# A change to a kernel

A Trainium2 kernel in raw Bass for eight cores. Each change is traced through the code before it is run; then its result is given, and at the end why.

## The inputs

From the reference program:

~~~python
D_MODEL = 1024
BATCH = 1
SEQ = 1024
DEPTH = 1
DEC_BATCH = 1
DEC_SEQ = 64
PAST_LEN = 1024
CHUNK = 64
HEAD_DIM = 64
N_HEADS = (D_MODEL // 2) // HEAD_DIM
ATT_DIM = N_HEADS * HEAD_DIM
CONV_DIM = D_MODEL // 2
CONV_W = 3
MIX_DIM = ATT_DIM + CONV_DIM
IN_DIM = 4 * ATT_DIM + N_HEADS + 4 * CONV_DIM
SPLIT_POINTS = (ATT_DIM, 2 * ATT_DIM, 3 * ATT_DIM, 4 * ATT_DIM, 4 * ATT_DIM + N_HEADS,
                4 * ATT_DIM + N_HEADS + CONV_DIM, 4 * ATT_DIM + N_HEADS + 2 * CONV_DIM,
                4 * ATT_DIM + N_HEADS + 3 * CONV_DIM)
Q_BLOCK = 128
ATTN_SCALE = HEAD_DIM ** -0.5
EPS = 1e-6
NEG = -1e30
kernel_name = "fox_shortconv_parallel_hybrid_step"
_drawn_inputs = setup_inputs
def setup_inputs(seed: int = 0) -> dict:
    key = jax.random.key(seed)
    ks = jax.random.split(key, 16)
    f32 = jnp.float32
    x_prompt = jax.random.normal(ks[0], (BATCH, SEQ, D_MODEL), f32)
    x_sample = jax.random.normal(ks[1], (DEC_BATCH, DEC_SEQ, D_MODEL), f32)
    cache_k = jax.random.normal(ks[2], (DEPTH, DEC_BATCH, PAST_LEN, N_HEADS, HEAD_DIM), f32)
    cache_v = jax.random.normal(ks[3], (DEPTH, DEC_BATCH, PAST_LEN, N_HEADS, HEAD_DIM), f32)
    cache_logf = jax.nn.log_sigmoid(3.0 + jax.random.normal(ks[4], (DEPTH, DEC_BATCH, PAST_LEN, N_HEADS), f32))
    state_conv = 0.5 * jax.random.normal(ks[5], (DEPTH, DEC_BATCH, CONV_W - 1, CONV_DIM), f32)
    norm_g = 1.0 + 0.01 * jax.random.normal(ks[6], (DEPTH, D_MODEL), f32)
    w_in = jax.random.normal(ks[7], (DEPTH, D_MODEL, IN_DIM), f32) * D_MODEL ** -0.5
    b_f = jax.random.uniform(ks[8], (DEPTH, N_HEADS), f32, minval=1.0, maxval=6.0)
    q_norm_g = 1.0 + 0.01 * jax.random.normal(ks[9], (DEPTH, HEAD_DIM), f32)
    k_norm_g = 1.0 + 0.01 * jax.random.normal(ks[10], (DEPTH, HEAD_DIM), f32)
    conv_w = jax.random.normal(ks[11], (DEPTH, CONV_W, CONV_DIM), f32) * CONV_W ** -0.5
    att_out_g = 1.0 + 0.01 * jax.random.normal(ks[12], (DEPTH, ATT_DIM), f32)
    conv_out_g = 1.0 + 0.01 * jax.random.normal(ks[13], (DEPTH, CONV_DIM), f32)
    w_out = jax.random.normal(ks[14], (DEPTH, MIX_DIM, D_MODEL), f32) * (0.5 * MIX_DIM ** -0.5)
    return {"x_prompt": x_prompt, "x_sample": x_sample, "cache_k": cache_k, "cache_v": cache_v,
            "cache_logf": cache_logf, "state_conv": state_conv, "norm_g": norm_g, "w_in": w_in,
            "b_f": b_f, "q_norm_g": q_norm_g, "k_norm_g": k_norm_g, "conv_w": conv_w,
            "att_out_g": att_out_g, "conv_out_g": conv_out_g, "w_out": w_out}
def setup_inputs(seed=0):
    import zlib
    import numpy as np
    out = dict(_drawn_inputs(seed))
    spreads = {}
    factors = {'cache_logf': 27.115,
     'state_conv': 9.285,
     'norm_g': 3.817,
     'q_norm_g': 8.0,
     'k_norm_g': 5.107,
     'att_out_g': 64.0,
     'conv_out_g': 64.0}
    for name, (base, spread) in spreads.items():
        noise = np.random.default_rng([zlib.crc32(name.encode()), seed]).standard_normal(out[name].shape)
        drawn = base * np.exp(spread * noise) if base else spread * noise
        out[name] = __import__('jax').numpy.asarray(drawn.astype(out[name].dtype))
    for name, factor in factors.items():
        out[name] = (out[name] * factor).astype(out[name].dtype)
    return out
~~~

## The kernel

This version passes the check below. Parts that the changes do not touch are left out, as marked.

~~~python
from contextlib import ExitStack
import concourse.bass as bass
from concourse import mybir
ALU = mybir.AluOpType
ACT = mybir.ActivationFunctionType
AX = mybir.AxisListType.X
F32 = mybir.dt.float32
F32R = mybir.dt.float32r
BF16 = mybir.dt.bfloat16
NCORES = 8
P = 128
DM = 1024
KD = DM // P
NH = 8
HD = 64
AD = NH * HD
CD = 512
CJ = CD // P
SEQ = 1024
NS = 64
QS = 10
PAST = 1024
PB = SEQ // P
OWN = PB - 1
NT = PB
NEW = PB
NB = 2 * PB + 1
EPS = 1e-6
HALO = 2
YC = P + QS
# ... lines 31 to 33 left out
KVF = 2 * AD + NH
CHUNKS = [(0, 320), (320, 640), (640, KVF)]
# ... lines 36 to 41 left out
NOUT = DM // P
OUT_ITEMS = [("z", 0), ("z", 1), ("z", 2), ("z", 3), ("a", 0), ("a", 1), ("a", 2), ("a", 3)]
SMALL = {}
for _name, _n in (("gx", KD), ("gq", 1), ("gk", 1), ("gk_row", HD), ("ga_g", CJ), ("gc_g", CJ), ("tap", CJ * 3), ("past", CJ * 2),
                  ("b_bc", NH), ("vis", NB), ("bias", NB)):
    SMALL[_name] = (sum(n for _, n in SMALL.values()), _n)
NSMALL = sum(n for _, n in SMALL.values())
TILES = list(range(PB))
# ... lines 50 to 61 stand in the diff
    with ctx:
        LIMIT = 229368
        def region(first, end=LIMIT):
            spot = [first]
            def put(name, shape, dt):
                size = 2 if dt == BF16 else 4
                for n in shape[1:]:
                    size *= n
                t = nc.alloc_sbuf_tensor_at(name, shape, dt, offset=spot[0])
                spot[0] += (size + 31) // 32 * 32
                assert spot[0] <= end, (name, spot[0], end)
                return t
            return put, spot
        put, spot = region(16512)
        squares_f = put("squares_f", [P, 2 * P], F32)
        ident, upto_f = squares_f[:, 0:P], squares_f[:, P:2 * P]
# ... lines 78 to 86 left out
        gx, gq, gk, gk_row, ga_g, gc_g, tap, past, b_bc, vis, bias = (small_f[:, c0:c0 + n] for c0, n in SMALL.values())
# ... lines 88 to 107 left out
        rden = put("rden", [P, NH + 1], F32)
        ho = put("ho", [P, KD, OC], F32)
        r_own = put("r_own", [P, OC], F32)
        own_at = spot[0]
        scratch = put("scratch", [P, KD * OC], F32)
        own_sq = scratch[:, :].rearrange("p (k n) -> p k n", k=KD)
        q_f = scratch[:, 0:CJ * YC].rearrange("p (j n) -> p j n", j=CJ)
        q_sq = scratch[:, CJ * YC:2 * CJ * YC].rearrange("p (j n) -> p j n", j=CJ)
        gates, _ = region(own_at, spot[0])
        gc = gates("gc", [P, CJ, YC], F32)
        ga = gates("ga", [P, CJ, YC], F32)
        z_at = spot[0]
        z = put("z", [P, CJ, YC], F32)
        masks_f = region(z_at, spot[0])[0]("masks_f", [P, MASKS], F32)
        z_inv = put("z_inv", [P, YC], F32)
        conv_at = spot[0]
        z_sq = put("z_sq", [P, CJ, YC], F32)
        conv, _ = region(conv_at, spot[0])
# ... lines 126 to 128 left out
        a_sq = region(conv_at, spot[0])[0]("a_sq", [P, CJ, YC], F32)
# ... lines 130 to 134 left out
        v_at = spot[0]
        v_sb = put("v_sb", [P, NT, AD], F32)
        k_fresh = region(v_at + K_NEW_IN * AD * 4, v_at + PB * AD * 4)[0]("k_fresh", [NS, AD], F32)
        keys_at = spot[0]
        k_sq = put("k_sq", [P, AD], F32)
        kn = put("kn", [P, 2, AD], F32)
        keys_end = spot[0]
# ... lines 142 to 148 stand in the diff
        put, spot = region(first)
        x_at = first + 2 * KD * KVF * 4
        w_hi = put("w_hi", [P, KD, KVF], F32R)
# ... lines 152 to 158 stand in the diff
        sel = put("sel", [P, NH, P], F32R)
        neg_ct = put("neg_ct", [P, NB * P], F32R)
        sums_at = spot[0]
        total = put("total", [P, NB, NH], F32)
        before = put("before", [P, NB, NH], F32)
# ... lines 164 to 166 left out
        sums_end = spot[0]
        pt_s = put("pt_s", [P, PB + 1, P], F32)
        prob = put("prob", [P, 2, SEQ], F32)
        pt = put("pt", [P, 2, PB, 2, P], F32)
        assert spot[0] <= x_at + KD * 2 * P * 4
# ... lines 172 to 176 left out
        assert spot[0] <= x_at + KD * 2 * P * 4
        put, spot = region(x_at + KD * 2 * P * 4)
        ckt = put("ckt", [P, CJ, PAST], F32)
        y_out = put("y_out", [P, NOUT, YC], F32)
        put, _ = region(sums_at, sums_end)
        y_sum = put("y_sum", [P, 3, YC], F32)
        ps = ctx.enter_context(nc.psum_tensor("ps", [P, 8, 512], F32))
        sem = lambda name: ctx.enter_context(nc.semaphore(name))
        consts_loaded = sem("consts_loaded")
        small_loaded = sem("small_loaded")
        x_first_loaded = [sem("x_first_loaded_0"), sem("x_first_loaded_1")]
# ... lines 188 to 194 stand in the diff
        cache_lf_loaded = sem("cache_lf_loaded")
        residual_loaded = sem("residual_loaded")
        k_stored = sem("k_stored")
        v_stored = sem("v_stored")
        lf_stored = sem("lf_stored")
# ... lines 200 to 203 left out
        dve_chain = sem("dve_chain")
# ... lines 205 to 214 left out
        w_low_made = sem("w_low_made")
# ... lines 216 to 231 left out
        own_normed = sem("own_normed")
# ... lines 233 to 244 left out
        z_normed = sem("z_normed")
        gates_made = sem("gates_made")
        z_gated = sem("z_gated")
# ... lines 248 to 259 left out
        den_inverted = sem("den_inverted")
        p_turned = sem("p_turned")
        p_taken_dve = sem("p_taken_dve")
        p_taken_act = sem("p_taken_act")
# ... lines 264 to 269 left out
        weighed = sem("weighed")
        att_put = sem("att_put")
# ... lines 272 to 290 left out
        def slot(b):
            return (b + RAW) % SLOTS
        def block(b):
            i = slot(b)
            return w_raw[:, i, 0:KD * P] if i < RAW else ring[:, i - RAW, :]
        def out_block(branch, n):
            return NOWN + OUT_ITEMS.index((branch, n // 2))
        def block_ready(b):
            return block_loaded[slot(b)], 16 * ((b + RAW) // SLOTS + (slot(b) >= RAW))
        def block_used(b):
            if b < NOWN:
                return block_made, b + 1
            branch, m = OUT_ITEMS[b - NOWN]
            return (out_z_made if branch == "z" else out_a_made), 2 * m + 2
        def own_cols(kind):
# ... lines 306 to 312 stand in the diff
        def x_raw(p):
            return (xr1 if p == 1 else xr0)[:, :].rearrange("p (k n) -> p k n", n=P)
        C_GROUPS = [(0, 4, True), (4, 8, True), (8, 12, False), (12, 16, True), (16, 17, False)]
        S_BANK = 5
        def c_taken(g):
# ... lines 318 to 320 left out
        def c_turned_at(g):
            s0, s1, _ = C_GROUPS[g]
# ... lines 323 to 326 left out
        def _(sp):
# ... lines 328 to 330 left out
                    sp.wait_ge(x_low_made, p if p > 2 else 1)
                sp.dma_start(x_raw(p), x_tiles[t]).then_inc(x_loaded[p % 2], 16)
            def load_x_part(p, k0, k1, loaded):
                sp.dma_start(x_raw(p)[:, k0:k1, :], x_tiles[TILES[p]][:, k0:k1, :]).then_inc(loaded, 16)
            def load_xt(p):
# ... lines 336 to 353 stand in the diff
                sp.dma_start(block(b), w_blocks[b]).then_inc(block_loaded[i], 16)
            sp.dma_start(small_f[:, :], small).then_inc(small_loaded, 16)
            load_w(0)
            load_x_part(0, 0, XK, x_first_loaded[0])
            load_x_part(1, 0, XK, x_first_loaded[1])
            load_w(1)
            load_x_part(0, XK, KD, x_loaded[0])
# ... lines 361 to 382 stand in the diff
                load_x(p + 1)
                load_block(3 * p)
                load_xt(p + 1)
                load_block(3 * p + 1)
# ... lines 387 to 391 left out
            for b in range(3 * LAST - 1, NOWN):
                load_block(b)
# ... lines 394 to 399 left out
            for b in range(NOWN, NOWN + 2):
                load_block(b)
            sp.wait_ge(chunk_made, 3 * NT)
            sp.dma_start(cv[:, :, :], cached_v).then_inc(cache_v_loaded, 16)
            load_block(NOWN + 2)
# ... lines 405 to 408 left out
            load_block(NOWN + 3)
# ... lines 410 to 415 left out
            for b in range(NOWN + 4, NOWN + NOUT):
                load_block(b)
            for j in range(0, NOUT, 2):
                sp.wait_ge(y_made, min(j + 2, NOUT - 1))
                if j + 2 == NOUT:
# ... lines 421 to 426 left out
            sp.wait_ge(y_stored, 16 * NOUT // 2)
        @program.scalar
        def _(act):
            def x_high(p):
                act.wait_ge(x_loaded[p % 2], 16 * (p // 2 + 1))
                if p >= 2:
                    act.wait_ge(chunk_made, 3 * (p - 1))
                k0 = XK if p < 2 else 0
                act.copy(x_view(p)[:, k0:KD, 0, :], x_raw(p)[:, k0:KD, :]).then_inc(x_high_made, 1)
            def x_first(p):
# ... lines 437 to 444 stand in the diff
                act.wait_ge(xt_loaded, 16 * (p + 1))
                act.activation(xt[:, :], xt[:, :], ACT.Square, accum_out=x_ss[:, t:t + 1]).then_inc(x_squared, 1)
                act.wait_ge(x_squared, p + 1)
                act.activation(x_rms[:, t:t + 1], x_ss[:, t:t + 1], ACT.Sqrt, scale=1.0 / DM, bias=eps_c[:, :]).then_inc(x_rooted, 1)
            def chunk_ready(p, c):
                act.wait_ge(chunk_made, chunks_made(p, c))
            def chunk_view(p, c):
                c0, c1 = CHUNKS[c]
                return ps[:, chunk_bank(p, c), 0:c1 - c0]
# ... lines 454 to 458 left out
            def square_b(p):
# ... lines 460 to 466 left out
                act.activation(v_sb[:, t, 0:V_B], bank[:, K_B:K_B + V_B], ACT.Copy, scale=x_inv[:, t:t + 1])
            def k_root(p):
# ... lines 469 to 471 left out
                act.activation(k_rms[:, t, :], k_ss[:, t, :], ACT.Sqrt, scale=1.0 / HD, bias=k_eps[:, t:t + 1]).then_inc(k_rooted, 1)
            def take_vf(p):
# ... lines 474 to 477 left out
                act.activation(v_sb[:, t, V_B:AD], bank[:, 0:V_C], ACT.Copy, scale=x_inv[:, t:t + 1])
                act.activation(fx[:, t, :], bank[:, V_C:V_C + NH], ACT.Copy, scale=x_inv[:, t:t + 1]).then_inc(vf_taken, 1)
            def kt_high(p):
# ... lines 481 to 483 left out
                if p == 0:
                    act.activation(kt_new[:, :, :], bank[:, :, 0:NS], ACT.Copy, scale=gk[:, :])
                for odd, (r, _) in enumerate(HALVES):
                    ins = act.copy(kt[r, odd:NH:2, t * P:(t + 1) * P], bank[r])
                ins.then_inc(kt_high_made, 1)
# ... lines 489 to 491 left out
            w_high(0, 0, W_FIRST)
            x_first(0)
            w_high(0, W_FIRST, KVF)
            x_first(1)
            w_high(1)
            x_high(0)
# ... lines 498 to 518 stand in the diff
            take_vf(1)
            tok(2)
            for p in range(2, LAST):
                if p > 2:
                    x_high(p + 1)
                square_a(p)
                if p == 4:
                    act.wait_ge(q_summed, 2)
                    for n in range(2):
                        act.activation(q_sq[:, 2 * n:2 * n + 2, :], ps[:, 6 + n, 0:2 * YC].rearrange("p (j n) -> p j n", n=YC), ACT.Sqrt,
                                       scale=1.0 / HD, bias=eps_c[:, :]).then_inc(q_rooted, 1)
# ... lines 530 to 538 left out
                tok(p + 1)
# ... lines 540 to 543 left out
                if p == 5:
                    act.wait_ge(q_scaled, 1)
                    for odd, (r, other) in enumerate(HALVES):
                        for to in (r, other):
                            ins = act.copy(qp_hi[to, odd:NH:2, :], q_f[r, :, 0:P])
                    ins.then_inc(q_high_made, 1)
# ... lines 550 to 560 left out
            act.activation(z_inv[:, :], ps[:, 7, 0:YC], ACT.Sqrt, scale=1.0 / CD, bias=eps_c[:, :]).then_inc(z_rooted, 1)
# ... lines 562 to 565 left out
            def take_c(g):
                s0, s1, _ = C_GROUPS[g]
# ... lines 568 to 581 left out
            def p_second(i):
                act.wait_ge(p_turned, 2 * i + 4)
                if i >= 4:
                    act.wait_ge(weighed, i // 2 - 1)
                act.copy(pt[:, i // 2 % 2, CJ:PB, i % 2, :], ps[:, 6, :].rearrange("p (b n) -> p b n", n=P)).then_inc(p_taken_act, 1)
            def att_high(j):
                act.wait_ge(att_put, j + 1)
# ... lines 589 to 592 left out
            act.activation(ga[:, :, :], ga[:, :, :], ACT.Silu).then_inc(gates_made, 1)
            act.activation(gc[:, :, :], gc[:, :, :], ACT.Silu).then_inc(gates_made, 1)
# ... lines 595 to 598 left out
            act.copy(pt_s[0:NS, NEW, :], ps[0:NS, 6, 0:P]).then_inc(p_taken_act, 1)
            soft(1)
            p_second(0)
            for i in range(2, NH):
                soft(i)
                if i == 2:
                    act.wait_ge(sample_weighed, 1)
                    act.wait_ge(sample_den_made, 1)
                    act.activation(o_s[:, :], ps[:, 2, 0:P], ACT.Copy, scale=rden[:, NH:NH + 1]).then_inc(o_taken, 1)
# ... lines 608 to 617 left out
            act.activation(a_inv[:, :], ps[:, 6, 0:YC], ACT.Sqrt, scale=1.0 / AD, bias=eps_c[:, :]).then_inc(a_rooted, 1)
        @program.gpsimd
        def _(pool):
# ... lines 621 to 626 left out
            pool.memset(head_ones[0:HD, 0:HD], 1.0).then_inc(pads_made, 1)
            pool.memset(head_ones[HD:P, HD:P], 1.0).then_inc(pads_made, 1)
            pool.wait_ge(pads_made, 7)
            pool.wait_ge(own_squared, 1)
            for n, half in enumerate((CJ, 2, 1)):
# ... lines 632 to 644 left out
            for n in range(NOUT - 1):
# ... lines 646 to 649 left out
        def _(dve):
            done = [0]
            def link(ins):
                done[0] += 1
                ins.then_inc(dve_chain, 1)
                dve.wait_ge(dve_chain, done[0])
            def x_low(p):
                dve.wait_ge(x_high_made, p + 1)
                v = x_view(p)
                ks = slice(XK if p < 2 else 0, KD)
                dve.tensor_tensor(v[:, ks, 1, :], x_raw(p)[:, ks, :], v[:, ks, 0, :].bitcast(F32), ALU.subtract).then_inc(x_low_made, 1)
            def x_first(p):
                dve.wait_ge(x_first_high, p + 1)
                v = x_view(p)
                dve.tensor_tensor(v[:, 0:XK, 1, :], x_raw(p)[:, 0:XK, :], v[:, 0:XK, 0, :].bitcast(F32), ALU.subtract).then_inc(x_first_low, 1)
# ... lines 665 to 671 stand in the diff
                dve.wait_ge(x_rooted, p + 1)
                dve.tensor_scalar(k_eps[:, t:t + 1], x_ss[:, t:t + 1], EPS / DM, EPS * EPS, ALU.mult, ALU.add)
                dve.reciprocal(x_inv[:, t:t + 1], x_rms[:, t:t + 1]).then_inc(x_inverted, 1)
            def k_sum(p):
                t = TILES[p]
                dve.wait_ge(k_squared, p + 1)
                dve.tensor_reduce(k_ss[:, t, :], k_sq[:, :].rearrange("p (h d) -> p h d", h=NH), AX, ALU.add).then_inc(k_summed, 1)
            def k_norm(p):
                t = TILES[p]
                heads = lambda a: a.rearrange("p (h d) -> p h d", d=HD)
# ... lines 682 to 685 left out
                na = K_A // HD
                for c, (h0, h1) in enumerate(((0, na), (na, NH))):
                    src = ps[:, chunk_bank(p, c), 0:(h1 - h0) * HD]
                    dve.tensor_tensor(heads(kn[:, p % 2, h0 * HD:h1 * HD]), heads(src),
                                      k_inv[:, t, h0:h1].unsqueeze(2).to_broadcast([P, h1 - h0, HD]), ALU.mult).then_inc(k_taken, 1)
                if t in (0, OWN):
# ... lines 692 to 694 left out
                    dve.tensor_tensor(heads(out[:, :]), heads(kn[0:r, p % 2, :]),
                                      gk_row[0:r, :].unsqueeze(1).to_broadcast([r, NH, HD]), ALU.mult).then_inc(k_gained, 1)
            def kt_low(p):
# ... lines 698 to 701 left out
                for odd, (r, other) in enumerate(HALVES):
                    ins = dve.tensor_tensor(kt[other, odd:NH:2, cols], bank[r], kt[r, odd:NH:2, cols].bitcast(F32), ALU.subtract)
                ins.then_inc(kt_low_made, 1)
            def take_block(b):
# ... lines 706 to 709 left out
                if kind in "qag":
                    to = {"q": q_f, "a": ga, "g": gc}[kind]
# ... lines 712 to 715 left out
                if kind == "h":
                    for to, c0, n in ((0, 0, HALO + P), (HALO + P, HALO + YC, HALO), (UC - QS + HALO, HALO + P, QS)):
                        ins = dve.tensor_tensor(u_sb[:, to:to + n], got[:, c0:c0 + n], c_sb[:, c0:c0 + n], ALU.mult)
                    ins.then_inc(block_taken, 1)
# ... lines 720 to 724 left out
                    link(dve.tensor_scalar(y_cv[:, :], u_sb[:, 0:UC], tap[:, j, 0:1], None, ALU.mult))
                    for n in (1, 2):
                        link(dve.scalar_tensor_tensor(out=y_cv[:, :], in0=u_sb[:, n:n + UC], scalar=tap[:, j, n:n + 1],
                                                      in1=y_cv[:, :], op0=ALU.mult, op1=ALU.add))
                if kind == "B":
# ... lines 730 to 741 stand in the diff
                link(dve.reciprocal(q_sq, q_sq))
                link(dve.tensor_tensor(q_f, q_f, q_sq, ALU.mult))
                for j in range(CJ):
                    for half in range(2):
                        r = slice(half * HD, (half + 1) * HD)
                        ins = dve.tensor_scalar(qs[r, j, half * QS:(half + 1) * QS], q_f[r, j, S0:YC], gq_new[r, :], None, ALU.mult)
                ins.then_inc(q_ready, 1)
                dve.tensor_scalar(q_f[:, :, 0:P], q_f[:, :, 0:P], gq_prompt[:, :], None, ALU.mult).then_inc(q_scaled, 1)
            dve.memset(eps_c[:, :], EPS).then_inc(consts_made, 1)
            dve.wait_ge(small_loaded, 16)
            w_lower(0, 0, W_FIRST)
            x_first(0)
            w_lower(0, W_FIRST, KVF)
            x_first(1)
            w_lower(1)
            x_low(0)
            w_lower(2)
            x_low(1)
# ... lines 760 to 775 stand in the diff
            dve.tensor_copy(mask_s_b[:, :], masks_f[:, P:P + NS])
            dve.tensor_copy(sel_s[:, :], masks_f[:, P + NS:MASKS]).then_inc(consts_made, 1)
# ... lines 778 to 783 stand in the diff
            take_block(1)
            tok(2)
            for p in range(2, LAST):
                b = OWN_AT[p][0]
                if p == 2:
# ... lines 789 to 794 left out
                else:
                    x_low(p + 1)
                    if p == 6:
                        dve.wait_ge(q_high_made, 1)
                        dve.wait_ge(pads_made, 7)
                        for odd, (r, _) in enumerate(HALVES):
                            ins = dve.tensor_tensor(qp_lo[r, odd:NH:2, :], q_f[r, :, 0:P], qp_hi[r, odd:NH:2, :].bitcast(F32),
                                                    ALU.subtract)
                        ins.then_inc(q_ready, 1)
# ... lines 804 to 808 left out
                tok(p + 1)
# ... lines 810 to 813 left out
            link(dve.tensor_tensor(fx[:, :, :], fx[:, :, :], b_bc[:, :].unsqueeze(1).to_broadcast([P, NT, NH]), ALU.add))
            link(dve.tensor_scalar(f2[:, :, :], fx[:, :, :], -1.0, None, ALU.mult))
# ... lines 816 to 820 left out
            dve.tensor_tensor(z[:, :, :], z[:, :, :], z_inv[:, :].unsqueeze(1).to_broadcast([P, CJ, YC]), ALU.mult).then_inc(z_normed, 1)
# ... lines 822 to 827 left out
            link(dve.tensor_tensor(f4[:, :, :], f4[:, :, :], f1[:, :, :], ALU.mult))
            link(dve.tensor_tensor(f3[:, :, :], f3[:, :, :], f4[:, :, :], ALU.add))
            dve.wait_ge(pads_made, 3)
            dve.scalar_tensor_tensor(out=lf[:, 0:PB, :], in0=fx[:, 0:PB, :], scalar=0.0, in1=f3[:, 0:PB, :], op0=ALU.min, op1=ALU.subtract)
# ... lines 832 to 838 left out
            link(dve.tensor_tensor(total[:, :, :], ps[:, 7, n:2 * n].rearrange("p (b h) -> p b h", h=NH),
                                   vis[:, :].unsqueeze(2).to_broadcast([P, NB, NH]), ALU.mult))
            link(dve.memset(before[:, 0:NEW + 2:NEW + 1, :], 0.0))
            for b in range(1, PB):
# ... lines 843 to 846 left out
            link(dve.tensor_tensor(before[:, :, :], before[:, :, :], bias[:, :].unsqueeze(2).to_broadcast([P, NB, NH]), ALU.subtract))
            link(dve.scalar_tensor_tensor(out=neg_c[:, :, :], in0=ps[:, 7, 0:n].rearrange("p (b h) -> p b h", h=NH), scalar=-1.0,
                                          in1=before[:, :, :], op0=ALU.mult, op1=ALU.subtract))
# ... lines 850 to 853 left out
            for half in range(2):
                first_of = sel_s[:, half * QS:P:QUAD].bitcast(F32)
                ins = dve.tensor_copy(sel[:, half:NH:2, :], first_of.unsqueeze(2).to_broadcast([P, CJ, P]))
            ins.then_inc(sel_made, 1)
            take_block(22)
            take_block(23)
            def take_c(g):
                s0, s1, _ = C_GROUPS[g]
# ... lines 862 to 868 left out
            def top(i):
                dve.wait_ge(scored, i + 2)
                s = score_bank(i)
                dve.tensor_reduce(neg_max[:, i:i + 1], ps[:, s:s + 2, :].rearrange("p b n -> p (b n)"), AX,
                                  ALU.max, negate=True).then_inc(max_made, 1)
            def invert_den(i):
                dve.wait_ge(exp_made, i + 2)
                dve.reciprocal(rden[:, i:i + 1], den[:, i:i + 1]).then_inc(den_inverted, 1)
            def p_first(i):
                dve.wait_ge(p_turned, 2 * i + 3)
                if i >= 4:
                    dve.wait_ge(weighed, i // 2 - 1)
                dve.tensor_copy(pt[:, i // 2 % 2, 0:CJ, i % 2, :], ps[:, 5, :].rearrange("p (b n) -> p b n", n=P)).then_inc(p_taken_dve, 1)
            def put_att(j):
                c0 = j % 2 * P
                dve.wait_ge(weighed, j + 1)
                link(dve.tensor_copy(rden_b[:, :], ps[:, 7, 2 * P + c0:3 * P + c0]))
                dve.tensor_tensor(att_t[:, j, 0:P], ps[:, 7, c0:c0 + P], rden_b[:, :], ALU.mult).then_inc(att_put, 1)
                dve.wait_ge(att_put, j + 1)
                dve.scalar_tensor_tensor(out=att_g[:, j, :], in0=att_t[:, j, :], scalar=ga_g[:, j:j + 1], in1=ga[:, j, :],
                                         op0=ALU.mult, op1=ALU.mult).then_inc(att_gated, 1)
            def put_z(n):
                dve.wait_ge(out_z_made, n + 1)
                dve.tensor_tensor(y_out[:, n, :], ps[:, Z_BANKS[n], 0:YC], y_out[:, n, :], ALU.add).then_inc(out_z_put, 1)
            take_c(3)
            take_c(0)
# ... lines 895 to 912 stand in the diff
                        r = slice(half * HD, (half + 1) * HD)
# ... lines 914 to 938 stand in the diff
            def finish(n):
                dve.wait_ge(out_a_made, n + 1)
                if n < NOUT - 1:
                    if n >= 3:
                        dve.wait_ge(y_made, n - 2)
                    dve.tensor_tensor(y_sum[:, n % 3, :], ps[:, A_BANKS[n], 0:YC], a_inv[:, :], ALU.mult).then_inc(y_normed, 1)
                else:
                    dve.wait_ge(y_made, n - 2)
                    link(dve.tensor_tensor(y_sum[:, n % 3, :], ps[:, A_BANKS[n], 0:YC], a_inv[:, :], ALU.mult))
                    dve.tensor_tensor(y_out[:, n, :], y_out[:, n, :], y_sum[:, n % 3, :], ALU.add).then_inc(y_last_made, 1)
            for n in range(NOUT):
                finish(n)
        @program.tensor
        def _(pe):
# ... lines 953 to 956 left out
            def chunk(p, c, k):
                c0, c1 = CHUNKS[c]
                x = x_view(p)
                w = slice(c0, c1)
                return product(ps[:, chunk_bank(p, c), 0:c1 - c0], x[:, k, 0, :], x[:, k, 1, :], w_hi[:, k, w], w_lo[:, k, w],
                               k == 0, k == KD - 1)
            def chunk_whole(p, c):
# ... lines 964 to 968 left out
                for k in range(KD):
                    m = chunk(p, c, k)
                m.then_inc(chunk_made, 1)
            def turn_k(p):
# ... lines 973 to 978 left out
                for j in range(CJ):
                    m = pe.transpose(ps[:, 5, j * P:(j + 1) * P], kn[:, p % 2, j * P:(j + 1) * P], ident)
                m.then_inc(k_turned, 1)
            def own_block(b):
                w = block(b).rearrange("p (k n) -> p k n", k=KD)
# ... lines 984 to 986 left out
                for k in range(KD):
                    m = pe.matmul(out, w[:, k, :], ho[:, k, cols], start=k == 0, stop=k == KD - 1)
                m.then_inc(block_made, 1)
            def own(b):
                if b == 0:
                    pe.wait_ge(own_normed, 1)
                elif b in (2, 3):
                    pe.wait_ge(k_taken, 4)
                elif b >= 4:
# ... lines 996 to 998 left out
            for n in range(WARM):
                pe.matmul(ps[:, 7, 0:P], ones_f[:, :], ones_f[:, :], start=True, stop=True)
            for k in range(KD):
                if k:
                    pe.wait_ge(w_low_made, k + 1)
                else:
                    pe.wait_ge(w_first_low, 1)
                for p in range(2):
                    if k == 0:
                        pe.wait_ge(x_first_low, p + 1)
                    elif k == XK:
                        pe.wait_ge(x_low_made, p + 1)
                    for c in range(3):
                        if k == 0 and p == 0 and c == 1:
                            pe.wait_ge(w_low_made, 1)
# ... lines 1014 to 1020 stand in the diff
            own(1)
            for p in range(2, LAST):
                b = OWN_AT[p][0]
                pe.wait_ge(x_low_made, p + 1)
                chunk_whole(p, 0)
# ... lines 1026 to 1060 left out
            def turn_c():
                turned = lambda s: neg_c2[:, s, :, :].rearrange("p h n -> p (h n)")
                pe.transpose(ps[0:2 * NH, 1, 0:P], turned(NB - 1), ident).then_inc(c_turned, 1)
                for n in range(CJ):
                    for g in range(CJ):
                        m = pe.matmul(ps[QUAD * g:QUAD * g + 2 * NH, 0, n * P:(n + 1) * P], turned(CJ * g + n), ident, start=True, stop=True)
# ... lines 1067 to 1072 left out
            pe.wait_ge(kt_low_made, PB)
# ... lines 1074 to 1078 left out
            def score_sample():
                for g in (4, 2, 3):
                    pe.wait_ge(*c_taken(g))
                for half in range(2):
                    c0 = (NEW + 1) * P + half * 512
                    pe.matmul(ps[:, S_BANK + half, :], sel_s[:, :], neg_ct[:, c0:c0 + 512], start=False, stop=True, skip_group_check=True)
# ... lines 1085 to 1089 left out
            def score(i):
                if i == 0:
                    pe.wait_ge(sel_made, 1)
                    pe.wait_ge(q_ready, 2)
                    pe.wait_ge(kt_low_made, PB)
                    pe.wait_ge(*c_taken(0))
                    pe.wait_ge(*c_taken(1))
                elif i == 1:
# ... lines 1098 to 1108 left out
            def turn_p(i):
                pe.wait_ge(exp_made, i + 2)
                for g in range(2):
                    if g:
                        pe.wait_ge(p_taken_act, i + 1)
                    elif i:
                        pe.wait_ge(p_taken_dve, i)
                    for n in range(CJ):
                        b = CJ * g + n
                        m = pe.transpose(ps[:, 5 + g, n * P:(n + 1) * P], prob[:, i % 2, b * P:(b + 1) * P], ident)
                    m.then_inc(p_turned, 1)
            def turn_sample():
                pe.wait_ge(exp_made, 1)
                for b in range(PB):
                    m = pe.transpose(ps[:, 2 if b < CJ else 7, b % CJ * P:(b % CJ + 1) * P], p_s[:, b * P:(b + 1) * P], ident)
                m.then_inc(p_turned, 1)
                pe.transpose(ps[0:NS, 6, 0:P], p_s[:, PAST:PAST + NS], ident).then_inc(p_turned, 1)
            def weigh_sample(part):
                pe.wait_ge(sample_p_taken, part + 1)
                if part == 0:
                    pe.wait_ge(cache_v_loaded, 16)
                for b in range(CJ * part, CJ * part + CJ):
                    for j in range(CJ):
                        rows_j = slice(j * QUAD, (j + 1) * QUAD)
                        pe.matmul(ps[rows_j, 2, 0:P], pt_s[:, b, rows_j], cv[:, b, j * P:(j + 1) * P], start=b == 0, stop=False)
                if part:
                    pe.wait_ge(p_taken_act, 1)
                    for j in range(CJ):
# ... lines 1137 to 1161 stand in the diff
                w = block(b).rearrange("p (i k n) -> p i k n", i=2, k=CJ)
                if k0 == 0:
                    pe.wait_ge(*block_ready(b))
                for k in range(k0, k1):
                    if branch == "a":
                        pe.wait_ge(att_gated, k + 1)
                    m = pe.matmul(ps[:, bank, 0:YC], w[:, n % 2, k, :], src[:, k, :], start=k == 0, stop=k == CJ - 1)
                if k1 == CJ:
                    m.then_inc(out_z_made if branch == "z" else out_a_made, 1)
            def out_z(n):
                bank = Z_BANKS[n]
                if n == 0:
                    pe.wait_ge(z_gated, 1)
                    pe.wait_ge(sample_put, 1)
                if bank == 2:
                    last = max([m for m in range(n) if Z_BANKS[m] == bank], default=-1)
                    if last >= 0:
                        pe.wait_ge(out_z_put, last + 1)
                else:
                    pe.wait_ge(exp_made, NH + 1 if bank == 3 else NH)
                project("z", n, bank, 0, CJ)
            def out_a_bank(n):
# ... lines 1184 to 1186 left out
                elif bank in Z_BANKS:
                    pe.wait_ge(out_z_put, max(m for m in range(NOUT) if Z_BANKS[m] == bank) + 1)
                elif bank == 5:
                    pe.wait_ge(p_taken_dve, NH)
                else:
                    pe.wait_ge(exp_made, NH + 1)
            score_sample()
# ... lines 1194 to 1201 stand in the diff
                    weigh_sample(1)
# ... lines 1203 to 1221 stand in the diff
                project("a", n, A_BANKS[n], 0, CJ - 1)
            pe.wait_ge(a_folded, CJ - 1)
            pe.wait_ge(p_taken_act, NH + 1)
            pe.matmul(ps[:, 6, 0:YC], ones_f[:, :], a_sq[:, 0, :], start=True, stop=True).then_inc(a_summed, 1)
            for n in range(EARLY):
                project("a", n, A_BANKS[n], CJ - 1, CJ)
            for n in range(EARLY, NOUT):
# ... lines 1229 to 1231 left out
_OUTS = [("y_t", (P, NOUT, YC)), ("k_own", (P, AD)), ("v_own", (P, AD)), ("lf_own", (P, NH)), ("k_new", (NS, AD)),
         ("v_new", (NS, AD)), ("lf_new", (NS, NH)), ("last_u", (P, CJ, 4))]
def kernel(**inputs):
# ... lines 1235 to 1241 left out
    def by_row_block(m):
        return np.ascontiguousarray(m.reshape(KD, P, -1).transpose(1, 0, 2))
# ... lines 1244 to 1246 left out
    outs = [by_row_block(a["w_out"][0][:, j * P:(j + 1) * P]) for j in range(NOUT)]
    for branch, m in OUT_ITEMS:
        rows = slice(CJ, KD) if branch == "z" else slice(0, CJ)
# ... lines 1250 to 1252 left out
    shared = {
        "w_kvf": by_row_block(np.concatenate([w[:, AD:3 * AD], w[:, f0:f0 + NH]], axis=1)),
        "w_blocks": np.stack(blocks).reshape(NOWN + NOUT, P, KD * P),
        "cached_kt": a["cache_k"][0, 0].reshape(PAST, CJ, P).transpose(2, 1, 0),
        "cached_v": a["cache_v"][0, 0].reshape(PB, P, AD).transpose(1, 0, 2),
        "cached_lf": a["cache_logf"][0, 0].reshape(PB, P, NH).transpose(1, 0, 2),
        "squares": np.concatenate([np.eye(P, dtype=np.float32), (q[:, None] <= q[None, :]).astype(np.float32)], axis=1),
    }
    gains = {
        "gx": a["norm_g"][0].reshape(KD, P).T, "gq": np.tile(a["q_norm_g"][0], 2)[:, None], "gk": np.tile(a["k_norm_g"][0], 2)[:, None],
        "gk_row": np.broadcast_to(a["k_norm_g"], (P, HD)), "ga_g": by_channel(a["att_out_g"])[:, :, 0],
        "gc_g": by_channel(a["conv_out_g"])[:, :, 0], "tap": by_channel(a["conv_w"][0]), "b_bc": np.broadcast_to(a["b_f"], (P, NH)),
# ... lines 1265 to 1275 left out
    for c in range(NCORES):
        tile_0 = x[0:P] if c == last_core else fresh
        order = [b for b in range(PB - 1) if b != c][c == last_core:] + [c]
# ... lines 1279 to 1289 left out
        seen = np.array([c == last_core] + [b <= c for b in order] + [True] * (NB - PB))
# ... lines 1291 to 1295 left out
        after = np.arange(NS)[None, :] > q0 + row[:, None] % QUAD % QS
# ... lines 1297 to 1310 left out
    heads = lambda m: m.reshape(1, 1, -1, NH, HD)
# ... lines 1312 to 1316 left out
~~~

## The check

Each version is built for the chip and then run in the instruction-level simulator with its race detector on. The run must end, and the outputs must be finite and agree with the reference within bounds. A version can fail by a data race, a semaphore race, a deadlock, NaN or inf, wrong values, a read of memory that it has not written, or a refusal by the build. The simulator fills memory that was never written with NaN and refuses most reads of bytes that still belong to an earlier tile.

## Change 1, to the kernel above

~~~diff
--- before.py
+++ after.py
@@ -50,12 +50,13 @@
 XK = 2
 W_FIRST = CHUNKS[0][1]
 HALVES = [(slice(0, HD), slice(HD, P)), (slice(HD, P), slice(0, HD))]
-WARM = 12
+WARM = 21
 QUAD = 32
 MASKS = P + NS + P
 K_NEW_IN = 6
 RAW = 3
 SLOTS = RAW + 4
+RAWS = RAW + 2
 def build(nc, x_tiles, x_rows, x_own, w_kvf, w_blocks, small, squares, masks, cached_kt, cached_v,
           cached_lf, y_t, k_own, v_own, lf_own, k_new, v_new, lf_new, last_u):
     ctx = ExitStack()
@@ -142,7 +143,8 @@
         w_raw = put("w_raw", [P, RAW, KVF], F32)
         ring_at = spot[0]
         ring = put("ring", [P, SLOTS - RAW, KD * P], F32)
-        early, _ = region(ring_at + KD * P * 4, spot[0])
+        early, _ = region(ring_at, spot[0])
+        w_raw_3 = early("w_raw_3", [P, KVF], F32)
         xr1 = early("xr1", [P, KD * P], F32)
         xo = early("xo", [P, KD, OC], F32)
         first = spot[0]
@@ -152,7 +154,10 @@
         w_lo = put("w_lo", [P, KD, KVF], F32R)
         xh = put("xh", [P, 2, KD * 2 * P], F32R)
         xr0 = put("xr0", [P, KD * P], F32)
+        xt_at = spot[0]
         xt = put("xt", [P, DM], F32)
+        w_raw_4 = region(xt_at)[0]("w_raw_4", [P, KVF], F32)
+        w_raws = [w_raw[:, n, :] for n in range(RAW)] + [w_raw_3[:, :], w_raw_4[:, :]]
         k_out = k_sq
         put, spot = region(first)
         cv = put("cv", [P, PB, AD], F32)
@@ -188,7 +193,7 @@
         x_loaded = [sem("x_loaded_0"), sem("x_loaded_1")]
         xt_loaded = sem("xt_loaded")
         xo_loaded = sem("xo_loaded")
-        raw_loaded = [sem(f"raw_loaded_{i}") for i in range(RAW)]
+        raw_loaded = [sem(f"raw_loaded_{i}") for i in range(RAWS)]
         block_loaded = [sem(f"block_loaded_{i}") for i in range(SLOTS)]
         cache_k_loaded = [sem("cache_k_loaded_0"), sem("cache_k_loaded_1")]
         cache_v_loaded = sem("cache_v_loaded")
@@ -306,7 +311,7 @@
             return slice(0, OC) if kind in "Ch" else slice(HALO, HALO + YC)
         def score_bank(i):
             return 3 if i % 2 else 0
-        Z_BANKS = [2, 2, 2, 2, 0, 1, 2, 3]
+        Z_BANKS = [2, 2, 2, 2, 2, 0, 1, 3]
         A_BANKS = [0, 1, 2, 3, 4, 5, 0, 1]
         def x_view(p):
             return xh[:, 1 - p % 2, :].rearrange("p (k s n) -> p k s n", s=2, n=P)
@@ -336,18 +341,23 @@
                 t = TILES[p]
                 if p:
                     sp.wait_ge(x_squared, p)
+                else:
+                    sp.wait_ge(w_low_made, RAWS)
                 sp.dma_start(xt[:, :], x_rows[t * P:(t + 1) * P, :]).then_inc(xt_loaded, 16)
             def load_w(k):
-                if k >= RAW:
-                    sp.wait_ge(w_low_made, k - RAW + 1)
-                sp.dma_start(w_raw[:, k % RAW, :], w_kvf[:, k, :]).then_inc(raw_loaded[k % RAW], 16)
+                if k >= RAWS:
+                    sp.wait_ge(w_low_made, k - RAWS + 1)
+                sp.dma_start(w_raws[k % RAWS], w_kvf[:, k, :]).then_inc(raw_loaded[k % RAWS], 16)
             def load_block(b):
                 i = slot(b)
                 if b >= SLOTS:
                     sp.wait_ge(*block_used(b - SLOTS))
                 elif i < RAW:
                     sp.wait_ge(w_low_made, KD)
+                elif i == RAW:
+                    sp.wait_ge(w_low_made, RAW + 1)
                 elif i == RAW + 1:
+                    sp.wait_ge(w_low_made, RAW + 1)
                     sp.wait_ge(x_low_made, 2)
                 elif i > RAW + 1:
                     sp.wait_ge(own_normed, 1)
@@ -361,22 +371,22 @@
             load_w(2)
             load_x_part(1, XK, KD, x_loaded[1])
             load_w(3)
+            load_w(4)
             sp.dma_start(xo[:, :, :], x_own).then_inc(xo_loaded, 16)
-            load_w(4)
+            load_w(5)
+            load_w(6)
+            load_w(7)
+            load_xt(0)
             sp.dma_start(squares_f[:, :], squares).then_inc(consts_loaded, 16)
             sp.dma_start(masks_f[:, :], masks).then_inc(consts_loaded, 16)
-            load_w(5)
-            load_xt(0)
-            load_w(6)
-            load_w(7)
             load_block(0)
+            load_block(1)
             load_x(2)
             load_xt(1)
-            load_block(1)
+            load_block(2)
+            load_block(3)
             load_xt(2)
             sp.dma_start(lf[:, NEW + 1:NB, :], cached_lf).then_inc(cache_lf_loaded, 16)
-            load_block(2)
-            load_block(3)
             load_block(4)
             for p in range(2, LAST):
                 load_block(3 * p - 1)
@@ -437,8 +447,8 @@
                 act.wait_ge(x_first_loaded[p], 16)
                 act.copy(x_view(p)[:, 0:XK, 0, :], x_raw(p)[:, 0:XK, :]).then_inc(x_first_high, 1)
             def w_high(k, c0=0, c1=KVF):
-                act.wait_ge(raw_loaded[k % RAW], 16 * (k // RAW + 1))
-                act.activation(w_hi[:, k, c0:c1], w_raw[:, k % RAW, c0:c1], ACT.Copy, scale=gx[:, k:k + 1]).then_inc(
+                act.wait_ge(raw_loaded[k % RAWS], 16 * (k // RAWS + 1))
+                act.activation(w_hi[:, k, c0:c1], w_raws[k % RAWS][:, c0:c1], ACT.Copy, scale=gx[:, k:k + 1]).then_inc(
                     w_high_made if c1 == KVF else w_first_high, 1)
             def tok(p):
                 t = TILES[p]
@@ -498,21 +508,20 @@
             w_high(2)
             x_high(1)
             w_high(3)
+            w_high(4)
             act.wait_ge(xo_loaded, 16)
             act.activation(own_sq, xo[:, :, :], ACT.Square).then_inc(own_squared, 1)
-            w_high(4)
-            w_high(5)
+            for k in range(5, KD):
+                w_high(k)
             act.wait_ge(own_summed, 1)
             act.activation(r_own[:, :], ps[:, 6, 0:OC], ACT.Sqrt, scale=1.0 / DM, bias=eps_c[:, :]).then_inc(own_rooted, 1)
             tok(0)
-            for k in range(6, KD):
-                w_high(k)
-            tok(1)
             square_a(0)
             square_b(0)
             x_high(2)
             k_root(0)
             take_vf(0)
+            tok(1)
             square_a(1)
             square_b(1)
             k_root(1)
@@ -665,7 +674,7 @@
             def w_lower(k, c0=0, c1=KVF):
                 high, low, n = (w_high_made, w_low_made, k + 1) if c1 == KVF else (w_first_high, w_first_low, 1)
                 dve.wait_ge(high, n)
-                dve.scalar_tensor_tensor(out=w_lo[:, k, c0:c1], in0=w_raw[:, k % RAW, c0:c1], scalar=gx[:, k:k + 1],
+                dve.scalar_tensor_tensor(out=w_lo[:, k, c0:c1], in0=w_raws[k % RAWS][:, c0:c1], scalar=gx[:, k:k + 1],
                                          in1=w_hi[:, k, c0:c1].bitcast(F32), op0=ALU.mult, op1=ALU.subtract).then_inc(low, 1)
             def tok(p):
                 t = TILES[p]
@@ -730,12 +739,11 @@
                     dve.tensor_tensor(z[:, j, 0:P], got[:, 0:P], y_cv[:, 0:P], ALU.mult)
                     dve.tensor_tensor(z[:, j, S0:YC], got[:, S0:YC], y_cv[:, UC - QS:UC], ALU.mult).then_inc(block_taken, 1)
                     dve.wait_ge(block_taken, b + 1)
-            def own_norm(k0, k1):
-                for k in range(k0, k1):
+            def own_norm():
+                for k in range(KD):
                     ins = dve.scalar_tensor_tensor(out=ho[:, k, :], in0=xo[:, k, :], scalar=gx[:, k:k + 1], in1=r_own[:, :],
                                                    op0=ALU.mult, op1=ALU.mult)
-                if k1 == KD:
-                    ins.then_inc(own_normed, 1)
+                ins.then_inc(own_normed, 1)
             def q_norm():
                 dve.wait_ge(pads_made, 3)
                 dve.wait_ge(q_rooted, 2)
@@ -760,16 +768,12 @@
             w_lower(3)
             link(dve.tensor_scalar(gq_new[:, :], gq[:, :], HD ** -0.5, None, ALU.mult))
             dve.tensor_tensor(gq_prompt[:, :], gq_new[:, :], gk[:, :], ALU.mult)
-            for k in range(4, 6):
+            for k in range(4, KD):
                 w_lower(k)
             dve.wait_ge(own_rooted, 1)
             link(dve.reciprocal(r_own[:, :], r_own[:, :]))
-            own_norm(0, 3)
-            w_lower(6)
-            own_norm(3, KD)
-            w_lower(7)
+            own_norm()
             tok(0)
-            tok(1)
             dve.wait_ge(consts_loaded, 32)
             dve.tensor_copy(ident_b[:, :], ident)
             dve.tensor_copy(future_b[:, :], masks_f[:, 0:P])
@@ -778,6 +782,7 @@
             k_sum(0)
             x_low(2)
             k_norm(0)
+            tok(1)
             k_sum(1)
             k_norm(1)
             take_block(0)
@@ -895,18 +900,25 @@
             take_c(1)
             top_sample()
             top(0)
+            top(1)
             dve.wait_ge(exp_made, 1)
             dve.reciprocal(rden[:, NH:NH + 1], den[:, NH:NH + 1]).then_inc(sample_den_made, 1)
             dve.wait_ge(p_turned, 1)
             for half, bank in enumerate((2, 7)):
                 dve.tensor_copy(pt_s[:, CJ * half:CJ * half + CJ, :], ps[:, bank, :].rearrange("p (b n) -> p b n", n=P)).then_inc(
                     sample_p_taken, 1)
-            top(1)
             invert_den(0)
             p_first(0)
             for i in range(2, NH):
                 top(i)
                 invert_den(i - 1)
+                if i == 2:
+                    dve.wait_ge(gates_made, 2)
+                    dve.wait_ge(z_normed, 1)
+                    for j in range(CJ):
+                        ins = dve.scalar_tensor_tensor(out=z[:, j, :], in0=z[:, j, :], scalar=gc_g[:, j:j + 1], in1=gc[:, j, :],
+                                                       op0=ALU.mult, op1=ALU.mult)
+                    ins.then_inc(z_gated, 1)
                 if i == 3:
                     dve.wait_ge(o_turned, 1)
                     for half in range(2):
@@ -914,25 +926,19 @@
                         src = ps[r, 2, P:2 * P].rearrange("p (j n) -> p j n", n=QUAD)
                         ins = dve.tensor_copy(att_t[r, :, S0:YC], src[:, :, half * QS:(half + 1) * QS])
                     ins.then_inc(sample_put, 1)
-                    dve.wait_ge(gates_made, 2)
-                    dve.wait_ge(z_normed, 1)
-                    for j in range(CJ):
-                        ins = dve.scalar_tensor_tensor(out=z[:, j, :], in0=z[:, j, :], scalar=gc_g[:, j:j + 1], in1=gc[:, j, :],
-                                                       op0=ALU.mult, op1=ALU.mult)
-                    ins.then_inc(z_gated, 1)
-                if i in (4, 6):
-                    put_att(i // 2 - 2)
-                p_first(i - 1)
                 if i == 4:
                     dve.wait_ge(residual_loaded, 16)
                 if i >= 4:
                     put_z(i - 4)
+                if i in (5, 7):
+                    put_att(i // 2 - 2)
+                p_first(i - 1)
             invert_den(NH - 1)
+            p_first(NH - 1)
+            put_z(4)
             put_att(2)
-            p_first(NH - 1)
-            for n in range(4, 7):
+            for n in range(5, NOUT):
                 put_z(n)
-            put_z(7)
             put_att(3)
             dve.wait_ge(a_rooted, 1)
             link(dve.reciprocal(a_inv[:, :], a_inv[:, :]))
@@ -1014,7 +1020,7 @@
                         m = chunk(p, c, k)
                         if k == KD - 1:
                             m.then_inc(chunk_made, 1)
-                if k == 3:
+                if k == 5:
                     pe.wait_ge(own_folded, 3)
                     pe.matmul(ps[:, 6, 0:OC], ones_f[:, :], own_sq[:, 0, :], start=True, stop=True).then_inc(own_summed, 1)
             own(0)
@@ -1137,25 +1143,22 @@
                         rows_j = slice(j * QUAD, (j + 1) * QUAD)
                         m = pe.matmul(ps[rows_j, 2, 0:P], pt_s[0:NS, NEW, rows_j], v_sb[0:NS, 0, j * P:(j + 1) * P], start=False, stop=True)
                     m.then_inc(sample_weighed, 1)
-            def weigh(p, part):
-                if part == 0:
-                    pe.wait_ge(p_taken_dve, 2 * p + 2)
-                    if p >= 2:
-                        pe.wait_ge(att_put, p - 1)
-                    pe.wait_ge(den_inverted, 2 * p + 2)
-                    for n, (r, _) in enumerate(HALVES):
-                        i = 2 * p + n
-                        pe.matmul(ps[r, 7, (2 + p % 2) * P:(3 + p % 2) * P], rden[:, i:i + 1].to_broadcast([P, HD]), ident,
-                                  start=True, stop=True)
-                else:
-                    pe.wait_ge(p_taken_act, 2 * p + 3)
+            def weigh(p):
+                pe.wait_ge(p_taken_dve, 2 * p + 2)
+                pe.wait_ge(p_taken_act, 2 * p + 3)
+                if p:
+                    pe.wait_ge(att_put, p)
+                pe.wait_ge(den_inverted, 2 * p + 2)
+                for n, (r, _) in enumerate(HALVES):
+                    i = 2 * p + n
+                    pe.matmul(ps[r, 7, (2 + p % 2) * P:(3 + p % 2) * P], rden[:, i:i + 1].to_broadcast([P, HD]), ident,
+                              start=True, stop=True)
                 cols = slice(p % 2 * P, (p % 2 + 1) * P)
-                for b in range(CJ * part, CJ * part + CJ):
+                for b in range(PB):
                     for n, (r, _) in enumerate(HALVES):
                         m = pe.matmul(ps[r, 7, cols], v_sb[:, b, p * P + n * HD:p * P + (n + 1) * HD], pt[:, p % 2, b, n, :],
                                       start=b == 0, stop=b == PB - 1)
-                if part:
-                    m.then_inc(weighed, 1)
+                m.then_inc(weighed, 1)
             def project(branch, n, bank, k0, k1):
                 b = out_block(branch, n)
                 src = z if branch == "z" else att_g
@@ -1194,8 +1197,8 @@
             score(0)
             score(1)
             turn_sample()
+            turn_p(0)
             weigh_sample(0)
-            turn_p(0)
             for i in range(2, NH):
                 score(i)
                 if i == 2:
@@ -1203,19 +1206,19 @@
                 elif i == 3:
                     pe.wait_ge(o_taken, 1)
                     pe.transpose(ps[:, 2, P:2 * P], o_s[:, :], ident).then_inc(o_turned, 1)
-                if i >= 3:
-                    weigh((i - 3) // 2, (i - 3) % 2)
+                if i in (4, 6):
+                    weigh(i // 2 - 2)
                 if i >= 4:
-                    out_z(i - 4)
+                    out_z(i - 3)
                 turn_p(i - 1)
-            weigh(2, 1)
-            out_z(4)
+                if i == 3:
+                    out_z(0)
+            weigh(2)
             out_z(5)
             turn_p(NH - 1)
             out_z(6)
             out_z(7)
-            weigh(3, 0)
-            weigh(3, 1)
+            weigh(3)
             EARLY = 3
             for n in range(EARLY):
                 out_a_bank(n)
~~~

### Trace

1. The diff in order.
 - `WARM` 12→21: more warm-up matmuls into bank 7. `RAWS = RAW + 2` = 5.
 - `early` now starts at `ring_at` and holds `w_raw_3`, `xr1`, `xo`. `w_raw_4` overlays `xt`. `w_raws` lists five raw slots, and `raw_loaded` has five semaphores.
 - `Z_BANKS` becomes [2,2,2,2,2,0,1,3].
 - SP: `load_xt(0)` gains a wait, `load_w` cycles over five slots, `load_block` gains waits on `w_low_made`, and the issue order changes.
 - ACT and DVE: `w_high`/`w_lower` index `w_raws`; `own_norm` is no longer split; `tok(1)` moves later.
 - DVE tail: `top(1)` earlier, `z_gated` at i=2, `put_att` at 5 and 7, new `put_z` places.
 - PE: own-sum matmul at k=5, `weigh(p)` whole, `turn_p(0)` before `weigh_sample(0)`, `out_z` moved.

2. Ring bytes. KVF = 1032, so `w_raw_3` takes 4128 bytes: 0–4128. `xr1` is 4128–8224. `xo` starts at 8224; with OC = 142 (HALO + YC + HALO, inferred from the column slices) it has 4544 bytes and ends at 12768, under 16384. The ring slots are 0–4096, 4096–8192, 8192–12288 and 12288–16384.

3. Can a block overwrite a live early tile?
 - Slot 3 touches only `w_raw_3`. `sp.wait_ge(w_low_made, RAW + 1)` is 4, so `w_lower(3)` is done, and only k=3 uses that tile (k=5,6,7 go to 0,1,2).
 - Slot 4 touches 32 bytes of `w_raw_3` and most of `xr1`. It waits for `w_low_made` 4 and `x_low_made` 2, and `x_raw(p)` gives `xr1` to p=1 alone.
 - Slot 5 touches the last 32 bytes of `xr1`, and its own branch waits only on `own_normed`. `load_block(1)`, which waits `x_low_made` 2, precedes `load_block(2)` on SP; that covers the tail.
 - `xo` is last read by `own_norm`, so `own_normed` covers slots 5 and 6. Slots 0–2 still wait for `w_low_made` 8.

4. `w_raw_4` against `xt`. The raw tile runs 32 bytes beyond the 4096 of `xt`. Is something live there? With x_at as base, `xh` is 0–16384, `xr0` to 20480, `xt` to 24576, `w_raw_4` to 24608. `ckt` starts at 8192 and ends at 24576, so `y_out` begins exactly under the tail. The residual DMA line is left out, but the printed late use of `y_out` follows by far the SP wait `w_low_made` 8 in `load_block(4)`. `y_out` itself reaches 28992, so the tail stays below a bound already allocated. `load_xt(0)` waits `w_low_made` 5, hence `w_lower(4)`, which waited on `w_high(4)`: both readers are finished.

5. Raw counts. `w_high(4)` waits `raw_loaded[4]` at 16; `w_high(5)` waits `raw_loaded[0]` at 32; `w_high(7)` waits `raw_loaded[2]` at 32. `load_w(5)`, `(6)`, `(7)` wait `w_low_made` 1, 2, 3. Each semaphore has one DMA in flight, since the second waits for the first's consumer. This respects the Trainium skill's DMA page, which says only the full 16 means the data has landed.

6. Does the start deadlock? ACT runs `w_high` through 7 before waiting `own_summed`. DVE runs `w_lower` through 7 before waiting `own_rooted`. PE at k=5 needs `w_low_made` 6 and `own_folded` 3, which comes from Pool after `own_squared`, issued by ACT before `w_high(5)`. SP reaches `load_xt(0)` once `w_low_made` is 5. ACT `tok(0)` then has its data and DVE `tok(0)` its root.

7. The moved `tok(1)`. ACT: `square_a(0)`, `square_b(0)`, `x_high(2)`, `k_root(0)`, `take_vf(0)`, `tok(1)`. DVE: `k_sum(0)`, `x_low(2)`, `k_norm(0)`, `tok(1)`, `k_sum(1)`. `x_high(2)` needs `x_loaded[0]` at 32: `load_x(2)` follows `load_block(1)`, whose waits are already met. `load_xt(1)` needs `x_squared` 1, from ACT `tok(0)`. `load_block(2)` and `(3)` need `own_normed`, which precedes DVE `tok(0)`; then `load_xt(2)` needs `x_squared` 2. No arrow points backward. The inner waits of `square_a`/`square_b` are left out; this placement has the same shape as the loop's `tok(p + 1)`.

8. Sample part. `turn_p(0)` writes bank 5 after `exp_made` 2 and bank 6 after `p_taken_act` 1, ACT's copy out of bank 6. `p_turned` is 2 after `turn_sample`, then 3 and 4, matching `p_first(0)` and `p_second(0)`. DVE `top(1)` needs `scored` 3; `score(1)` precedes `turn_sample` on PE. The rest of `score(1)`'s waits is left out. `weigh_sample(0)` writes bank 2 after `sample_p_taken` 1, so the bank-2 copy is done.

9. Trips of the main loop.
 - i=2: DVE gates z after `gates_made` 2, issued by ACT before `soft(1)`.
 - i=3: PE waits `o_taken`, turns into bank 2; DVE copies, raises `sample_put`; PE `turn_p(2)`, then `out_z(0)` waits `z_gated` and `sample_put`.
 - i=4: PE `weigh(0)` needs `p_taken_dve` 2, `p_taken_act` 3, `den_inverted` 2, all from earlier heads. `out_z(1)` needs `out_z_put` 1; DVE `put_z(0)` comes before `p_first(3)`, so it does not wait on `turn_p(3)`.
 - i=5: `out_z(2)` needs put 2, from `put_z(1)`; then `put_att(0)` with `weighed` 1; `p_first(4)` needs `p_turned` 11, after `out_z(2)`.
 - i=6: `weigh(1)` needs `att_put` 1, `p_taken_dve` 4, `p_taken_act` 5. DVE i=5 made the first; `p_first(4)` does not depend on it.
 - i=7: `out_z(4)` needs put 4 from `put_z(3)`; `put_att(1)` has `weighed` 2; `p_first(6)` needs `weighed` 2.
 - Tail: `weigh(2)` needs `att_put` 2, `p_taken_dve` 6. `turn_p(7)` needs `p_taken_dve` 7. DVE then `p_first(7)`, `put_z(4)` (made 5), `put_att(2)` (weighed 3), `put_z(5..7)`. `weigh(3)` needs `att_put` 3, `p_taken_dve` 8, `p_taken_act` 9. Nothing circular.

10. ACT's `att_high(j)` waits `att_put` j+1, and its place in the loop is left out. If it stands after `soft(4)`, `att_put` 1 needs only `exp_made` 6 and work already issued, so it would be met. The unseen place gets no finding.

11. Bank 7. Could PE write while DVE reads? The skill's PSUM page makes any two engines on one bank and quadrant a collision. `weigh(p)` for p>0 waits `att_put` p, raised by the second bank-7 read of `put_att(p-1)`; the first read is linked before it. `weigh(0)` follows `weigh_sample(1)`, which waited `sample_p_taken` 2. The `rden` products finish before the weigh group's `start=True`, so clearing bits loses nothing; the two halves occupy different quadrants.

12. Output banks. n=1..4 in bank 2 wait `out_z_put` 1..4. n=5,6 use banks 0,1 after `exp_made` 8, head 6's exp; n=7 uses bank 3 after `exp_made` 9. `out_a_bank` computes bank 2→5, 0→6, 1→7, 3→8 from the new list, matching the DVE `put_z` order. Its first branch is left out.

13. Weighing. Reuse of bytes is covered by counted waits and no cycle appears. The riskiest access is the 32-byte overhang of `xr1` into ring slot 5, closed by `sp.wait_ge(x_low_made, 2)` ahead of it on SP; next is `w_raw_4` under `xt`, closed by `sp.wait_ge(w_low_made, RAWS)`. The residual doubt is the hidden ACT loop. The forecast is a pass.

Verdict before the run: it passes the check (chance of passing: 86 in 100).

### Result

The version passed the check. It also gave the right result on a Trainium2 chip.

## Why change 1 passed

A near version failed with a data race:

~~~text
PsumBankConflict: PSUM bank conflict (core 0): PE WRITE(ps) and the earlier DVE READ(ps) both use PSUM bank 7, partitions 0-31, and nothing orders them: the earlier instruction is DVE instruction #235 and engine PE is only synchronized with DVE instructions through #233.
Prior Instruction I-1074 : DVE TensorTensor wait:S[dve_chain]>=51 out=[dt.float32@att_t_124_set:[[552, 128], [1, 128]]] in=[dt.float32@ps_set+3584:[[4096, 128], [1, 128]], dt.float32@rden_b_123_set:[[128, 128], [1, 128]]] op=AluOpType.mult  update:S[att_put]++1
[cut]
~~~

From that version to this one:

~~~diff
--- before.py
+++ after.py
@@ -1147,6 +1147,6 @@
                 pe.wait_ge(p_taken_dve, 2 * p + 2)
                 pe.wait_ge(p_taken_act, 2 * p + 3)
-                if p >= 2:
-                    pe.wait_ge(att_put, p - 1)
+                if p:
+                    pe.wait_ge(att_put, p)
                 pe.wait_ge(den_inverted, 2 * p + 2)
                 for n, (r, _) in enumerate(HALVES):
~~~

The change could most easily have broken at bank 7, which `weigh(p)` writes and `put_att(p - 1)` reads. The closing line is `pe.wait_ge(att_put, p)` under `if p:`.

Before the change, DVE ran `put_att(0)` ahead of `p_first(3)`. `weigh(1, 0)` waited for `p_taken_dve` 4, which covered both bank-7 reads. Now `p_first(3)` runs at i=4 and `put_att(0)` at i=5, so that count comes too early. The same holds for `p_taken_dve` 6 against `put_att(1)` and 8 against `put_att(2)`.

The near version kept `if p >= 2:` with `p - 1`, so `weigh(1)` had no `att_put` wait. Its message names a DVE read at `ps_set+3584`, which is 7 × 512, into the first 128 columns of `att_t`. That is the multiply of `put_att(0)`; the PE write is likely `weigh(1)`. PE's last link, #233, is likely `put_z(1)`, through `out_z(2)`.

The two head pairs' columns differ, but the Trainium skill's PSUM page puts the collision at bank and quadrant, and the message agrees. The near version on a chip: not run.

The trace in hindsight. The forecast was right. Step 11 decided it: it names the bank-7 rule, the two reads of `put_att(p-1)` and the wait on `att_put` p. Step 9 supplies the order behind it, with `put_att(0)` at i=5 and `weigh(1)` at i=6. Step 13 ranked the `xr1` overhang as riskiest; the near version's failure lay in bank 7, which step 11 had closed.

Steps 4, 7, 10 and 12 rested partly on left-out lines (the residual load, the waits inside `square_a` and `square_b`, the place of `att_high`, the first branch of `out_a_bank`), and step 2 inferred OC = 142. The pass settles those doubts for the simulator, and the correct chip run supports it.

To carry over. When a PSUM read is moved later on its engine, list the waits that covered it only through program order. Check that the next write to the same bank and quadrant, other columns included, now waits for a count that covers that read.
